# A change to a kernel

A Trainium2 kernel in raw Bass. Each change is traced through the code before it is run; then its result is given, and at the end why.

## The inputs

From the reference program:

~~~python
D_MODEL = 1024
BATCH = 1
SEQ = 1024
DEPTH = 2
CTX_LEN = 256
GRID_W = 64
F32 = jnp.float32
GLA_HEADS = 4
GLA_DK = 64
GLA_DV = 64
GLA_GATE_RANK = 16
GLA_GATE_NORM = 16.0
GLA_CHUNK = 64
DIFF_HEADS = 4
DIFF_DH = 32
DIFF_DV = 2 * DIFF_DH
SWA_HEADS = 8
SWA_KV_HEADS = 2
SWA_Q_PER_KV = SWA_HEADS // SWA_KV_HEADS
SWA_DH = 64
WINDOW = 128
BLOCK = 128
ROPE_BASE = 10000.0
GLA_QK_W = GLA_HEADS * GLA_DK
GLA_V_W = GLA_HEADS * GLA_DV
DIFF_QK_W = DIFF_HEADS * 2 * DIFF_DH
DIFF_V_W = DIFF_HEADS * DIFF_DV
SWA_Q_W = SWA_HEADS * SWA_DH
SWA_KV_W = SWA_KV_HEADS * SWA_DH
IN_SPLITS = (GLA_QK_W, GLA_QK_W, GLA_V_W, GLA_V_W, GLA_GATE_RANK, GLA_GATE_RANK,
             DIFF_QK_W, DIFF_QK_W, DIFF_V_W, SWA_Q_W, SWA_KV_W, SWA_KV_W)
IN_WIDTH = 2 * GLA_QK_W + 2 * GLA_V_W + 2 * GLA_GATE_RANK + 2 * DIFF_QK_W + DIFF_V_W + SWA_Q_W + 2 * SWA_KV_W
MIX_WIDTH = GLA_V_W + DIFF_V_W + SWA_Q_W
FFN_HIDDEN = ((8 * D_MODEL // 3 + 255) // 256) * 256
def setup_inputs(seed: int = 0) -> dict:
    key = jax.random.key(seed)
    ks = jax.random.split(key, 20)
    D = D_MODEL
    def nrm(k, shape, s):
        return jax.random.normal(k, shape, F32) * s
    return {
        'x': nrm(ks[0], (BATCH, SEQ, D), 1.0),
        'c': nrm(ks[1], (BATCH, D), 1.0),
        'ctx': nrm(ks[2], (BATCH, CTX_LEN, D), 1.0),
        'c_ctx': nrm(ks[3], (D,), 1.0),
        'w_ada': nrm(ks[4], (DEPTH, D, 6 * D), 0.5 * D ** -0.5),
        'b_ada': nrm(ks[5], (DEPTH, 6 * D), 0.02),
        'w_in': nrm(ks[6], (DEPTH, D, IN_WIDTH), D ** -0.5),
        'w_gla_gate': nrm(ks[7], (DEPTH, 2, GLA_GATE_RANK, GLA_QK_W), GLA_GATE_RANK ** -0.5),
        'b_gla_gate': nrm(ks[8], (DEPTH, 2, GLA_QK_W), 0.1),
        'gla_norm_g': 1.0 + nrm(ks[9], (DEPTH, GLA_DV), 0.02),
        'diff_lambda': nrm(ks[10], (DEPTH, 4, DIFF_DH), 0.1),
        'diff_norm_g': 1.0 + nrm(ks[11], (DEPTH, DIFF_DV), 0.02),
        'swa_sink': nrm(ks[12], (DEPTH, SWA_HEADS), 0.5),
        'w_out': nrm(ks[13], (DEPTH, MIX_WIDTH, D), MIX_WIDTH ** -0.5 * DN_BETA),
        'ln_g': 1.0 + nrm(ks[14], (DEPTH, 2, D), 0.02),
        'ln_b': nrm(ks[15], (DEPTH, 2, D), 0.02),
        'w_ffn_gate': nrm(ks[16], (DEPTH, D, FFN_HIDDEN), D ** -0.5),
        'w_ffn_up': nrm(ks[17], (DEPTH, D, FFN_HIDDEN), D ** -0.5),
        'w_ffn_down': nrm(ks[18], (DEPTH, FFN_HIDDEN, D), FFN_HIDDEN ** -0.5 * DN_BETA),
    }
def setup_inputs(seed=0):
    import zlib
    import numpy as np
    out = dict(_drawn_inputs(seed))
    spreads = {}
    factors = {'ctx': 5.035,
     'b_ada': 4.993,
     'w_gla_gate': 7.588,
     'b_gla_gate': 8.0,
     'gla_norm_g': 51.24,
     'diff_lambda': 8.0,
     'diff_norm_g': 44.266,
     'swa_sink': 200.0}
    for name, (base, spread) in spreads.items():
        noise = np.random.default_rng([zlib.crc32(name.encode()), seed]).standard_normal(out[name].shape)
        drawn = base * np.exp(spread * noise) if base else spread * noise
        out[name] = __import__('jax').numpy.asarray(drawn.astype(out[name].dtype))
    for name, factor in factors.items():
        out[name] = (out[name] * factor).astype(out[name].dtype)
    return out
~~~

## The kernel

This version passes the check below. Parts that the changes do not touch are left out, as marked.

~~~python
import math
from contextlib import ExitStack
import concourse.bass as bass
import concourse.mybir as mybir
F32 = mybir.dt.float32
F32R = mybir.dt.float32r
I32 = mybir.dt.int32
ALU = mybir.AluOpType
ACT = mybir.ActivationFunctionType
AX = mybir.AxisListType
P = 128
LAYERS = 2
D = 1024
KT = D // P
N_CTX, N_LAT = 256, 1024
T = N_CTX + N_LAT
CTX_TILES, LAT_TILES = N_CTX // P, N_LAT // P
TILES = CTX_TILES + LAT_TILES
BANK = 512
# ... lines 20 to 27 left out
T_GQ, T_GK, T_GO = 0, 2, 4
T_DQ, T_DK, T_SQ, T_SK = 6, 8, 10, 14
IN_TILES = 15
PLAIN_TILES = 6
IN_ORDER = [T_GK, T_GK + 1, T_GQ, T_GQ + 1, T_GO] + list(range(T_DQ, IN_TILES)) + [T_GO + 1]
# ... lines 33 to 40 left out
CH = 128
NCH = T // CH
LEVELS = [64, 32, 16, 8, 4, 2, 1]
DIFF_HEADS, DIFF_DH = 4, 32
EARLY_HEADS = 3
SWA_HEADS, SWA_Q_PER_KV, SWA_DH = 8, 4, 64
# ... lines 47 to 63 left out
        self.r, self.units, self.before = r, units, before
# ... lines 65 to 78 left out
def allocators(nc, ctx, phase):
    def sb(name, shape, dt=F32):
        return ctx.enter_context(nc.sbuf_tensor(name, shape, dt))
    def ps(name, shape):
        return ctx.enter_context(nc.psum_tensor(name, shape, F32))
    def sem(name):
        return nc.alloc_semaphore(phase + name)
# ... lines 86 to 90 left out
def projection_weights(nc, ctx, layer, ring=None):
    sb, _, sem = allocators(nc, ctx, f"in_w{layer}_")
    nm = f"in_w{layer}_"
# ... lines 94 to 101 left out
    sb, _, sem = allocators(nc, ctx, f"ring{layer}_")
# ... lines 103 to 109 left out
def first_norm(nc, t, res):
    with nc.cleanup_on_exit(), ExitStack() as ctx:
        sb, ps, sem = allocators(nc, ctx, "first_")
# ... lines 113 to 158 left out
        def _(sp):
# ... lines 160 to 162 left out
            def load_chunk(c):
# ... lines 164 to 166 left out
                for j in range(4):
                    part = slice(c * BANK + j * P, c * BANK + (j + 1) * P)
# ... lines 169 to 295 left out
def norm_tiles(nc, t, res, kind, layer, tiles, last):
    with nc.cleanup_on_exit(), ExitStack() as ctx:
        sb, ps, sem = allocators(nc, ctx, f"norm_{kind}{layer}_")
        nm = f"norm_{kind}{layer}_"
# ... lines 300 to 328 left out
            mix_stored = [(outproj["stored"][s], 32 * ((len(tiles) + 1 - s) // 2)) for s in range(2)]
# ... lines 330 to 368 left out
        def chunk(i, u):
            if kind == "input" and isinstance(i, int) and i + u // 2 == 0:
                return 1, bass.ds((i * 2 + u) * BANK, BANK)
            return (layer if kind == "input" else layer + 1), bass.ds(i * 2 * BANK + (u + 2) * BANK, BANK)
# ... lines 373 to 596 left out
        def _(pool):
# ... lines 598 to 602 left out
            for st in streams:
                for dst, at in ((shift, next_mod[1]), (scale, next_mod[2])):
                    pool.dma_start(dst[:, st, :], t["mod"][next_mod[0], 1 - st, at * D:(at + 1) * D].rearrange("(k p) -> p k", p=P)).then_inc(columns_in, 16)
# ... lines 606 to 619 left out
def input_projection(nc, t, res, layer, begun, loaded):
    with nc.cleanup_on_exit(), ExitStack() as ctx:
        sb, ps, sem = allocators(nc, ctx, f"in{layer}_")
        nm = f"in{layer}_"
# ... lines 624 to 626 left out
        stage = sb(nm + "stage", [P, 2, T])
        swap = sb(nm + "swap", [P, 2, N_LAT])
        tables = sb(nm + "tables", [P, 2, 2, N_LAT])
# ... lines 630 to 636 left out
        ghi = sb(nm + "ghi", [P, 2, BANK], F32R)
        glo = sb(nm + "glo", [P, 2, BANK], F32R)
        acc = ps(nm + "acc", [P, 6, BANK])
        GL = ps(nm + "gate_logits", [P, 2, BANK])
        GATE_PAIRS = TILES // 2
# ... lines 642 to 650 left out
        min_done, g_done, ghi_done, glo_done, g_out = sem("min_done"), sem("g_done"), sem("ghi_done"), sem("glo_done"), sem("g_out")
# ... lines 652 to 658 left out
        stored = [sem(f"stored{s}") for s in range(2)]
# ... lines 660 to 664 left out
        LAST = IN_TILES - 1
# ... lines 666 to 681 left out
        def plains(n, s):
            return sum(not IN_ROPE[i] for i in range(s, n, 2))
# ... lines 684 to 691 left out
        def _(sp):
            def load(n):
# ... lines 694 to 717 left out
            def store_gates(j):
                sp.wait_ge(glo_done, j + 1)
                for part, src in enumerate((ghi, glo)):
                    for c in range(2):
                        sp.dma_start(t["gates"][part, :, :, 2 * j + c, :], src[:, c, :].bitcast(F32).rearrange("p (h k) -> p h k", h=4)).then_inc(g_out, 16)
            def store_heads(n):
                m = ropes(n)
                sp.wait_ge(out_lo, m + 1)
                rows = slice((IN_ORDER[n] - PLAIN_TILES) * P, (IN_ORDER[n] - PLAIN_TILES + 1) * P)
# ... lines 727 to 729 left out
            for n in range(0 if not loaded else 2, 2):
                load(n)
# ... lines 732 to 734 left out
            for n in range(2, IN_TILES):
                load(n)
                if n == 5:
                    pass_ranks()
                if 0 <= n - 6 < GATE_PAIRS:
# ... lines 740 to 749 stand in the diff
            pool.memset(wg[:, :, :, :], 0.0).then_inc(wg_zero, 1)
            pool.wait_ge(wg_zero, 1)
            for n, base in enumerate((0, 64)):
# ... lines 753 to 757 left out
            for part in range(2):
                pool.dma_start(t["heads"][part, HEAD_SK:HEAD_SK + P, T:PAD_T], zero[:, :]).then_inc(pad_out, 16)
# ... lines 760 to 831 left out
        def _(act):
# ... lines 833 to 841 left out
            def evacuate(n, first, end):
                for c, (t0, tn) in list(enumerate(chunks_of(n)))[first:end]:
                    act.wait_ge(chunk_done, number[(n, c)] + 1)
                    act.copy(stage[:, n % 2, t0:t0 + tn], acc[:, bank(n, c), 0:tn]).then_inc(evacuated, 1)
            def free_stage(n):
                if n >= 2 and IN_ROPE[n - 2]:
                    act.wait_ge(out_lo, ropes(n - 1))
                elif n >= 2:
                    act.wait_ge(stored[n % 2], plains(n, n % 2) * 16)
            def finish_plain(n):
                s, rows = n % 2, slice(IN_ORDER[n] * P, (IN_ORDER[n] + 1) * P)
                free_stage(n)
                parts = len(chunks_of(n)) - 1 if n == LAST else len(chunks_of(n))
                evacuate(n, 0, parts)
                act.wait_ge(evacuated, number[(n, parts - 1)] + 1)
                if n == LAST:
                    first, last = chunks_of(n)[0], chunks_of(n)[-1]
                    a, b = first[0], chunks_of(n)[parts - 1][0] + chunks_of(n)[parts - 1][1]
                    act.dma_start(t["proj"][rows, a:b], stage[:, s, a:b]).then_inc(stored[s], 16)
# ... lines 861 to 867 stand in the diff
            def finish_rope(n):
                free_stage(n)
                evacuate(n, 0, len(chunks_of(n)))
# ... lines 871 to 899 left out
            def high_gates(j):
                act.wait_ge(g_done, j + 1)
                if j:
                    act.wait_ge(g_out, 64 * j)
                    act.wait_ge(glo_done, j)
                act.copy(ghi[:, :, :], gate[:, :, :]).then_inc(ghi_done, 1)
# ... lines 906 to 908 left out
            for u in units:
# ... lines 910 to 916 left out
                if u + 2 < IN_TILES:
                    split(u + 2)
                if u == 0:
                    split_values("B")
                if 0 <= u - FIRST_GATE < GATE_PAIRS:
# ... lines 922 to 928 stand in the diff
        def _(dve):
            def gates(j):
                dve.wait_ge(logits, j + 1)
                dve.wait_ge(abs_done, j + 1)
                if j == 0:
                    for s in range(2, 4):
                        dve.wait_ge(v_out[s], 16 * TILES // 2)
                else:
                    dve.wait_ge(glo_done, j)
                dve.tensor_scalar(gate[:, :, :], GL[:, :, :], 0.0, None, ALU.min).then_inc(min_done, 1)
                dve.wait_ge(min_done, j + 1)
                dve.wait_ge(log_done, j + 1)
                dve.tensor_tensor(gate[:, :, :], gate[:, :, :], absx[:, :, :], ALU.subtract).then_inc(g_done, 1)
                dve.wait_ge(ghi_done, j + 1)
                dve.tensor_tensor(glo[:, :, :], gate[:, :, :], ghi[:, :, :].bitcast(F32), ALU.subtract).then_inc(glo_done, 1)
            def rope(n):
                s, m, table = n % 2, ropes(n) + 1, 0 if IN_ORDER[n] < T_SQ else 1
                r = ropes(n) % 2
                a = first_column(n)
                x = stage[:, s, N_CTX:T]
# ... lines 949 to 954 left out
                dve.tensor_tensor(x, x, cos[:, table, :], ALU.mult).then_inc(cos_done, 1)
                dve.tensor_tensor(swap[:, r, :], swap[:, r, :], sin[:, table, :], ALU.mult).then_inc(sin_done, 1)
# ... lines 957 to 962 left out
                dve.tensor_copy(shi[:, a:T], stage[:, s, a:T]).then_inc(out_hi, 1)
                dve.wait_ge(out_hi, m)
                dve.tensor_tensor(slo[:, a:T], stage[:, s, a:T], shi[:, a:T].bitcast(F32), ALU.subtract).then_inc(out_lo, 1)
# ... lines 966 to 969 left out
            for u in range(IN_TILES):
                if IN_ROPE[u]:
                    rope(u)
                if 0 <= u - FIRST_GATE < GATE_PAIRS:
                    gates(u - FIRST_GATE)
def output_projection_buffers(nc, layer):
    nm = f"outproj{layer}_"
    sizes = [("wlo", [P, KT, D], F32R), ("whi", [P, KT, D], F32R), ("mix", [P, KT, P], F32), ("mhi", [P, 2, KT, P], F32R), ("mlo", [P, 2, KT, P], F32R)]
    start = (nc.sbuf_top - 4 * sum(math.prod(shape[1:]) for _, shape, _ in sizes)) // 64 * 64
    out, offset = {"start": start}, start
    for name, shape, dt in sizes:
        out[name] = nc.alloc_sbuf_tensor_at(nm + name, shape, dt, offset=offset)
        if name in ("mhi", "mlo"):
            out["ffn_w" + name[1:]] = nc.alloc_sbuf_tensor_at(nm + "ffn_w" + name[1:], [P, 2, D], dt, offset=offset)
        offset += 4 * math.prod(shape[1:])
    out["mhi_at"] = start + 4 * (2 * KT * D + KT * P)
    out["wraw"] = nc.alloc_sbuf_tensor_at(nm + "wraw", [P, KT, D], F32, offset=start)
    for name in ("w_hi", "lo_pool", "lo_dve", "mix_in", "mix_hi", "mix_lo"):
        out[name] = nc.alloc_semaphore(nm + name)
    out["w_in"] = [nc.alloc_semaphore(nm + f"w_in{j}") for j in range(KT // 2)]
    out["stored"] = [nc.alloc_semaphore(nm + f"stored{s}") for s in range(2)]
    return out
def pair_of_rows(j):
# ... lines 993 to 998 stand in the diff
    return {
        "start": nc.sbuf_base,
        "keys": sb(nm + "keys", [96, 2 * EARLY_HEADS, T], F32R),
# ... lines 1002 to 1011 left out
def load_differential_keys(sp, t, dst, h, done):
    rows = slice(HEAD_DK + 64 * h, HEAD_DK + 64 * h + 64)
    for j, part in enumerate((0, 1, 0)):
        sp.dma_start(dst[32 * j:32 * j + 32, :, :].bitcast(F32), t["heads"][part, rows, 0:T].rearrange("(a p) n -> p a n", p=32)).then_inc(done, 16)
def load_differential_queries(sp, t, dst, column, done):
    for j, part in enumerate((0, 0, 1)):
        sp.dma_start(dst[32 * j:32 * j + 32, :, :].bitcast(F32),
                     t["heads"][part, HEAD_DQ:HEAD_DQ + 2 * P, bass.ds(column, P)].rearrange("(a p) n -> p a n", p=32)).then_inc(done, 16)
def gated_linear_attention(nc, t, res, layer, tiles):
    with nc.cleanup_on_exit(), ExitStack() as ctx:
        sb, ps, sem = allocators(nc, ctx, f"gla{layer}_")
        nm = f"gla{layer}_"
        ident = res["ident"]
        H, STEPS, RING = 4, 5, 3
        NS = H * STEPS
        HALF = P // 2
        BACK = [1, 0] + list(range(NCH - 1, 1, -1))
# ... lines 1029 to 1039 stand in the diff
        side = sb(nm + "side", [P, 2])
        XAB = sb(nm + "XAB", [P, 2, 2, T])
        A = sb(nm + "A", [P, 2, NCH, P])
        V = sb(nm + "V", [P, NCH, 2 * P])
        KT_ = sb(nm + "KeT", [P, NCH, P])
        S = sb(nm + "S", [P, 2, NCH, HALF])
        dec = sb(nm + "dec", [P, 2, NCH])
        masks = sb(nm + "masks", [P, 5, P], I32)
        out, stored = res["early"]["mixed"], res["early"]["gla_stored"]
        go = sb(nm + "go", [P, 2, T])
        zero = sb(nm + "zero", [P, BANK], F32R)
        normg = sb(nm + "normg", [P, 1])
        block_mean = sb(nm + "block_mean", [P, P])
# ... lines 1053 to 1064 stand in the diff
        unit_done, act_took, dve_took, bank_left = sem("unit_done"), sem("act_took"), sem("dve_took"), sem("bank_left")
        silu_done, gate_ready, squared, rs_done, og_done = (
            sem("silu_done"), sem("gate_ready"), sem("squared"), sem("rs_done"), sem("og_done"))
        block = ctx.enter_context(nc.Block())
        proj = t["proj"]
# ... lines 1070 to 1073 left out
        for g in range(NS):
# ... lines 1075 to 1080 left out
            elif p == 1:
                plan(("level", h, 0), "act", 2)
                plan(("states", h), "dve", NCH - 1)
# ... lines 1084 to 1091 left out
        for name, engine in ((("output", H - 1), "act"), (("mean", 1), "act"), (("root", 1), "dve")):
# ... lines 1093 to 1106 left out
        def levels_of(g):
            h, p = divmod(g, STEPS)
            return [] if p == 0 else list(range(2 * p - 2, min(2 * p, len(LEVELS))))
        def x_before(g):
            return sum(len(levels_of(j)) or 1 for j in range(g))
# ... lines 1112 to 1115 left out
        def level_number(h, l):
            return h * len(LEVELS) + l
        def fslot(s, c):
            return U[:, s, c * HALF:(c + 1) * HALF]
        def bslot(s, c):
            return U[:, s, 3 * BANK - T // 2 + c * HALF:3 * BANK - T // 2 + (c + 1) * HALF]
        def chunk(c):
            return slice(c * P, (c + 1) * P)
        def halves(ap, m):
            return ap.rearrange("p (n h m) -> p n h m", h=2, m=m)
        UP, DOWN = slice(0, HALF), slice(HALF, P)
# ... lines 1127 to 1141 stand in the diff
            for half in range(2):
# ... lines 1143 to 1148 stand in the diff
                gates(h)
                sp.wait_ge(unit_done, made(("diagonal", h - 2)))
                sp.wait_ge(x_dve, x_count(h - 2, len(LEVELS) - 1))
                sp.wait_ge(x_pool, x_count(h - 2, len(LEVELS) - 1))
                keys_and_queries(h)
# ... lines 1154 to 1157 left out
            for i in range(2):
                sp.wait_ge(dve_took, taken(("root", i)))
                sp.dma_start(t["mix"][i * P:(i + 1) * P, t0:], out[:, i, t0:]).then_inc(stored, 16)
        @block.gpsimd
        def _(pool):
# ... lines 1163 to 1167 left out
            pool.memset(side[UP, 0:1], 1.0).then_inc(side_set, 1)
# ... lines 1169 to 1172 left out
            def decays(h):
                ends = E[:, h * STEPS % 2, 0, :].rearrange("p (c n) -> p c n", n=P)[:, :, P - 1]
                if h >= 2:
                    pool.wait_ge(dve_took, taken(("states", h - 2)))
                if h:
                    pool.wait_ge(x_pool, x_before(h * STEPS))
                pool.tensor_copy(dec[UP, h % 2, 1:9], ends[UP, 1:9]).then_inc(dec_done, 1)
# ... lines 1180 to 1184 left out
            for g in range(NS):
                h, p = divmod(g, STEPS)
                pool.wait_ge(e_done, first_piece[g + 1])
                if p == 0:
                    pool.wait_ge(kq_in[h % 2], 64 * (h // 2 + 1))
# ... lines 1190 to 1202 stand in the diff
                if g >= NS or k >= len(pieces[g]):
                    return
                h, p = divmod(g, STEPS)
# ... lines 1206 to 1208 left out
                    pe.wait_ge(e_done, q - 1)
                if p == 0 and k == 0:
                    pe.wait_ge(g_in[h], 32)
# ... lines 1212 to 1219 stand in the diff
                if n >= 2:
                    pe.wait_ge(act_took if taker[n - 2][0] == "act" else dve_took, taken(order[n - 2]))
                return n % 2
            def keys(h):
                s = slot(("keys", h))
                pe.wait_ge(x_dve, ab_count(h))
                pe.wait_ge(x_pool, ab_count(h))
                for c in range(NCH):
                    if c == 8:
                        pe.wait_ge(bank_left, left(("keys", h)) + 1)
                    pe.transpose(fslot(s, c), XAB[UP, h % 2, 1, chunk(c)], ident[UP, UP])
                    mm = pe.transpose(bslot(s, c), XAB[DOWN, h % 2, 0, chunk(c)], ident[DOWN, DOWN])
# ... lines 1232 to 1234 left out
            def diagonal(h):
                s = slot(("diagonal", h))
                for c in range(C0, C0 + NA // 2):
# ... lines 1238 to 1244 stand in the diff
            def states(h):
                s = slot(("states", h))
                pe.wait_ge(act_took, taken(("keys", h)))
                if h == 0:
                    pe.wait_ge(load["v"], 16)
                for j in range(NCH - 1):
                    for rows, c in ((UP, j), (DOWN, BACK[j])):
                        mm = pe.matmul(U[rows, s, j * HALF:(j + 1) * HALF], KT_[:, c, rows], V[:, c, h * HALF:(h + 1) * HALF], start=True, stop=True)
                mm.then_inc(unit_done, 1)
            def level(h, l):
                s = slot(("level", h, l))
                v = level_number(h, l)
                pe.wait_ge(x_dve, x_count(h, l))
                pe.wait_ge(x_pool, x_count(h, l))
                pe.wait_ge(key_part, 2 * (v + 1))
                for c in ASKED:
                    mm = pe.matmul(U[:, s, chunk(c)], XK[:, v % 2, chunk(c)], X[:, v % RING, chunk(c)], start=True, stop=True)
                mm.then_inc(unit_done, 1)
            def output(h):
                s = slot(("output", h))
                pe.wait_ge(act_took, taken(("level", h, 1)))
                pe.wait_ge(dve_took, taken(("level", h, len(LEVELS) - 1)))
# ... lines 1267 to 1289 left out
            def mean(i):
                s = slot(("mean", i))
                pe.wait_ge(squared, i + 1)
                pe.wait_ge(load["bm"], 16)
# ... lines 1294 to 1304 left out
            pe.wait_ge(tables_set, 2)
# ... lines 1306 to 1340 left out
        def _(act):
            def exponential(g, k):
# ... lines 1343 to 1346 left out
                if k == 0 and g >= 2:
                    act.wait_ge(x_dve, x_before(g - 1))
                    act.wait_ge(x_pool, x_before(g - 1))
# ... lines 1350 to 1352 left out
                if g % STEPS == 4:
                    act.activation(E[:, g % 2, 0, c0 * P:(c0 + n) * P], DP[:, q % 2, 0:n * P], ACT.Exp, scale=1.0 / GATE_NORM).then_inc(e_done, 1)
# ... lines 1355 to 1357 left out
            def take_output(h):
                act.wait_ge(unit_done, made(("output", h)))
                rows = slice(HALF * (h % 2), HALF * (h % 2) + HALF)
                act.activation(out[rows, h // 2, t0:], U[rows, at[("output", h)] % 2, t0:T], ACT.Copy, scale=0.125).then_inc(act_took, 1)
            def take_keys(h):
# ... lines 1363 to 1366 left out
                act.copy(KT_[:, :, UP], U[:, s, 0:T // 2].rearrange("p (c n) -> p c n", n=HALF)).then_inc(act_took, 1)
                act.copy(KT_[:, :, DOWN], U[:, s, 3 * BANK - T // 2:3 * BANK].rearrange("p (c n) -> p c n", n=HALF)).then_inc(act_took, 1)
            def take_level(h, l):
                m, s = LEVELS[l], at[("level", h, l)] % 2
                act.wait_ge(unit_done, made(("level", h, l)))
                act.wait_ge(dve_took, taken(("diagonal", h)))
                u = U[:, s, t0:T].rearrange("p (c n) -> p c n", n=P)
                for n in range(HALF // m):
                    lo, hi = slice(2 * m * n, 2 * m * n + m), slice(2 * m * n + m, 2 * m * n + 2 * m)
                    act.copy(A[lo, h % 2, C0:, hi], u[lo, :, hi]).then_inc(act_took, 1)
                    act.copy(A[hi, h % 2, C0:, lo], u[hi, :, lo]).then_inc(act_took, 1)
            def key_parts(g, k):
                if g >= NS or k >= len(levels_of(g)):
                    return
                h, l = g // STEPS, levels_of(g)[k]
                m, v = LEVELS[l], level_number(h, l)
                if v == 0:
                    act.wait_ge(side_set, 3)
                act.wait_ge(x_pool, x_count(h, l))
                act.wait_ge(x_dve, x_count(h, l))
                if v >= 2:
                    act.wait_ge(unit_done, made(("level",) + divmod(v - 2, len(LEVELS))))
                for half in range(2):
                    act.activation(halves(XK[:, v % 2, t0:], m)[:, :, half, :], halves(X[:, v % RING, t0:], m)[:, :, half, :],
                                   ACT.Copy, scale=side[:, half:half + 1]).then_inc(key_part, 1)
            def take_mean(i):
                act.wait_ge(unit_done, made(("mean", i)))
                act.activation(sd[:, i, 2 * C0:], U[:, at[("mean", i)] % 2, 2 * C0:2 * NCH], ACT.Sqrt, bias=eps[:, 0:1]).then_inc(act_took, 1)
            def squares(i):
# ... lines 1396 to 1398 left out
                act.activation(square[:, t0:], out[:, i, t0:], ACT.Square).then_inc(squared, 1)
# ... lines 1400 to 1402 left out
            for g in range(NS):
# ... lines 1404 to 1424 left out
                if h == 0 and p == 4:
                    act.wait_ge(load["go"], 16)
                    act.activation(go[:, :, :], go[:, :, :], ACT.Silu).then_inc(silu_done, 1)
            take_output(H - 1)
            squares(1)
# ... lines 1430 to 1437 stand in the diff
                if g >= NS:
                    return
                h, p = divmod(g, STEPS)
                ls = levels_of(g)
                if k >= max(1, len(ls)):
                    return
                dve.wait_ge(e_done, first_piece[g + 1])
                if p == 0:
# ... lines 1446 to 1459 stand in the diff
                if h >= 2:
                    dve.wait_ge(unit_done, made(("output", h - 2)))
                dve.scalar_tensor_tensor(A[:, h % 2, C0:, :], U[:, s, t0:T].rearrange("p (c n) -> p c n", n=P), 2.0,
                                         ident[:, :].rearrange("p (a n) -> p a n", a=1).to_broadcast([P, NA, P]), ALU.mult, ALU.mult).then_inc(dve_took, 1)
            def take_states(h):
# ... lines 1465 to 1469 left out
                for j in range(NCH - 1):
                    if j:
                        dve.wait_ge(dve_took, taken(("states", h)) - NCH + 1 + j)
                    dve.scalar_tensor_tensor(S[:, r, j + 1, :], S[:, r, j, :], dec[:, r, j:j + 1], U[:, s, j * HALF:(j + 1) * HALF],
                                             ALU.mult, ALU.add).then_inc(dve_took, 1)
            def take_level(h, l):
# ... lines 1476 to 1480 left out
                mask = masks[:, l - 2:l - 1, :].to_broadcast([P, NA, P])
                dve.copy_predicated(A[:, h % 2, C0:, :], mask, U[:, s, t0:T].rearrange("p (c n) -> p c n", n=P)).then_inc(dve_took, 1)
            def gate_output(i):
# ... lines 1484 to 1486 left out
                dve.tensor_tensor(out[:, i, t0:], out[:, i, t0:], go[:, i, t0:], ALU.mult).then_inc(og_done, 1)
# ... lines 1488 to 1490 left out
            def take_root(i):
                dve.wait_ge(unit_done, made(("root", i)))
                dve.wait_ge(og_done, i + 1)
                dve.tensor_tensor(out[:, i, t0:], out[:, i, t0:], U[:, at[("root", i)] % 2, t0:T], ALU.mult).then_inc(dve_took, 1)
            weigh(0, 0)
            for g in range(NS):
                h, p = divmod(g, STEPS)
                weigh(g + 1, 0)
                if p == 0:
                    weigh(g + 1, 1)
                    if h == 0:
                        dve.wait_ge(kq_in[0], 64)
                        dve.wait_ge(load["mask"], 16)
# ... lines 1504 to 1513 left out
                if h == 1 and p == 0:
                    dve.wait_ge(silu_done, 1)
                    dve.wait_ge(load["g"], 32)
                    dve.tensor_scalar(go[:, :, :], go[:, :, :], normg[:, 0:1], None, ALU.mult).then_inc(gate_ready, 1)
# ... lines 1518 to 1527 left out
    sb, _, sem = allocators(nc, ctx, f"local{layer}_")
    nm = f"local{layer}_"
# ... lines 1530 to 1539 left out
def load_local_queries(sp, t, local, b, tile):
    for part in range(2):
        sp.dma_start(local["qhl"][64 * part:64 * part + 64, b % Q_RING, :, :].bitcast(F32),
                     t["heads"][part, HEAD_SQ:HEAD_SQ + 4 * P, tile * P:(tile + 1) * P].rearrange("(a p) n -> p a n", p=64)).then_inc(local["tile_in"][b % Q_RING], 16)
# ... lines 1544 to 1547 left out
        rows = slice(64 * half, 64 * half + 64)
# ... lines 1549 to 1552 left out
def sliding_window_attention(nc, t, res, layer, tiles):
    with nc.cleanup_on_exit(), ExitStack() as ctx:
        sb, ps, sem = allocators(nc, ctx, f"swa{layer}_")
        nm = f"swa{layer}_"
        ident = res["ident"]
        H, J = SWA_HEADS, SWA_Q_PER_KV
        LAG, RING, PTS = 2, 3, 9
# ... lines 1560 to 1592 left out
        stored = outproj["stored"]
# ... lines 1594 to 1629 left out
        def _(sp):
            def load_chunk(n):
# ... lines 1632 to 1637 left out
                for j in range(4):
                    part = slice(c * BANK + j * P, c * BANK + (j + 1) * P)
                    sp.dma_start(B[32 * j:32 * j + 2, n % AR, :], t["b_ada"][l:l + 1, part].to_broadcast([2, P])).then_inc(w_in[n % AR], 16)
            sp.wait_ge(c_set, 2)
            for b, tile in enumerate(tiles):
                if b >= Q_RING:
                    sp.wait_ge(scores, (b - Q_RING + 1) * H)
# ... lines 1645 to 1654 left out
            sp.wait_ge(stored[0], 32)
# ... lines 1656 to 1752 left out
        def _(act):
# ... lines 1754 to 1771 left out
            def output(b):
                act.wait_ge(pv_done, weighed_before(first_turn[2 * b + 2] - 1))
                if b >= 2:
                    act.wait_ge(stored[b % 2], 32 * (b // 2))
                act.copy(oT[:, b % 2, :], O[:, b % 2, :]).then_inc(o_done, 1)
            def store_chunk(n):
                l, c = chunks[n]
                act.wait_ge(row_done, n + 1)
                for j in range(4):
                    part = slice(c * BANK + j * P, c * BANK + (j + 1) * P)
                    act.dma_start(t["mod"][l, :, part], R[32 * j:32 * j + 2, n % AR, :]).then_inc(row_out[n % AR], 16)
            def store(b):
                tile = groups[2 * b][1]
                act.wait_ge(o_done, b + 1)
                for g in range(2):
                    rows = slice(4 * P + g * 256, 4 * P + g * 256 + 256)
                    act.dma_start(t["mix"][rows, tile * P:(tile + 1) * P].rearrange("(j p) n -> p j n", p=64),
                                  oT[64 * g:64 * g + 64, b % 2, :].rearrange("p (j n) -> p j n", j=J)).then_inc(stored[b % 2], 16)
# ... lines 1790 to 1870 left out
def differential_attention(nc, t, res, layer, tiles):
    with nc.cleanup_on_exit(), ExitStack() as ctx:
        sb, ps, sem = allocators(nc, ctx, f"diff{layer}_")
        nm = f"diff{layer}_"
        ident = res["ident"]
        H = DIFF_HEADS
# ... lines 1877 to 1883 left out
        t0, tn = tiles[0] * P, len(tiles) * P
# ... lines 1885 to 1905 left out
        E = sb(nm + "e", [P, 4, 2, T])
        W = sb(nm + "w", [P, 4, T])
        WT = sb(nm + "wT", [P, 2, T])
        oT, stored = early["mixed"], early["diff_stored"]
# ... lines 1910 to 1912 left out
        k_in = early["k_in"] + [sem(f"k_in{h}") for h in range(EARLY_HEADS, H)]
# ... lines 1914 to 1926 left out
        def done(i, u):
# ... lines 1928 to 1943 left out
        def _(sp):
            def body(i, first):
                for s in range(2):
                    if not first:
                        sp.wait_ge(scores, 2 * (done(i, s * H + H - 1) - UN))
# ... lines 1949 to 1957 left out
            for i in range(2):
                sp.wait_ge(normed, i + 1)
                sp.dma_start(t["mix"][(2 + i) * P:(3 + i) * P, t0:t0 + tn], oT[:, i, t0:t0 + tn]).then_inc(stored, 16)
        @block.tensor
        def _(pe):
# ... lines 1963 to 1967 left out
            def score(i, r, c):
                h = r % H
                wait_count(pe, exp_done, 2 * (done(i, r) - 1) + c - 1)
# ... lines 1971 to 1974 left out
            def step(i, r, live):
                if live(0):
                    if r % H == 0:
                        pe.wait_ge(q_in[r // H], (i - first_pair) * 48 + 48)
                    if isinstance(i, int):
                        pe.wait_ge(k_in[r % H], 48)
                    score(i, r, 0)
                if live(REST) and not is_ctx(i):
                    u = r - REST
                    pe.wait_ge(copied[0], done(i, u))
                    turn(i, u, 2)
                if live(WEIGH):
# ... lines 1987 to 1989 left out
                    pe.wait_ge(copied[1], done(i, u) + (1 if live(REST) else 0))
                    pe.wait_ge(copied[0], done(i, u))
                    wait_count(pe, o_done, done(i, u) - 1)
# ... lines 1993 to 2139 left out
def swiglu(nc, t, res, layer, last):
    with nc.cleanup_on_exit(), ExitStack() as ctx:
        sb, ps, sem = allocators(nc, ctx, f"ffn{layer}_")
        nm = f"ffn{layer}_"
# ... lines 2144 to 2153 left out
        NT = len(normed_tiles)
        left_tiles = [tt for t0, tn in passes[1] for tt in range(t0 // P, (t0 + tn) // P)]
        NL = len(left_tiles)
# ... lines 2157 to 2190 left out
        UP = ps(nm + "up", [P, 2, BANK])
# ... lines 2192 to 2239 left out
        assert hidden_at(G, 0) not in (hidden_at(G - 1, 0), hidden_at(G - 1, 1))
# ... lines 2241 to 2246 left out
        GATE, UPPER, DOWN = (0, 2), (1, 3), (4, 5)
# ... lines 2248 to 2266 left out
        def _(sp):
# ... lines 2268 to 2290 left out
            def load_late_constants():
                for dst, at in ((late_shift, 3), (late_scale, 4)):
                    sp.dma_start(dst[:, :], t["mod"][layer, 0, at * D:(at + 1) * D].rearrange("(k p) -> p k", p=P)).then_inc(late_in, 16)
# ... lines 2294 to 2459 left out
        def _(pool):
# ... lines 2461 to 2482 left out
            if not last:
                for st in range(2):
                    for dst, at in ((shift, 0), (scale, 1)):
                        pool.dma_start(dst[:, st, :], t["mod"][layer + 1, 1 - st, at * D:(at + 1) * D].rearrange("(k p) -> p k", p=P)).then_inc(const_in, 16)
# ... lines 2487 to 2517 left out
        def _(pe):
# ... lines 2519 to 2527 left out
            def gate_and_up(q, f):
                for j, bank, done, freed in ((GATE[f], GT, gate_done, silu_done), (UPPER[f], UP, up_done, mul_done)):
# ... lines 2530 to 2533 left out
                    for c, (t0, tn) in enumerate(chunks_of(q, f)):
# ... lines 2535 to 2540 left out
                        mm.then_inc(done, 1)
# ... lines 2542 to 2614 left out
        def _(dve):
# ... lines 2616 to 2661 left out
            def shifted(k):
# ... lines 2663 to 2665 left out
                done = left_last if last and k == NT + NL - 1 else h_done
                dve.scalar_tensor_tensor(y, y, rstd[:, 0:1], lnb[:, :], ALU.mult, ALU.add).then_inc(done, 1)
# ... lines 2668 to 2670 left out
            def multiply(q, f):
                for c, (t0, tn) in enumerate(chunks_of(q, f)):
# ... lines 2673 to 2675 left out
                    dve.tensor_tensor(sg[:, n % 2, 0:tn], UP[:, n % 2, 0:tn], sg[:, n % 2, 0:tn], ALU.mult).then_inc(mul_done, 1)
# ... lines 2677 to 2798 left out
def build(nc, t):
    with ExitStack() as outer:
        outer.enter_context(nc.allow_non_contiguous_dma(reason="columns of modulation and gate biases: a few KB"))
        ident = outer.enter_context(nc.sbuf_tensor("ident", [P, P], F32))
        res = {"ident": ident, "silu_c": outer.enter_context(nc.sbuf_tensor("silu_c", [P, KT, 2], F32))}
        with nc.cleanup_on_exit(), ExitStack() as ctx:
            ident_in = nc.alloc_semaphore("ident_in")
# ... lines 2806 to 2808 left out
                sp.dma_start(ident[:, :], t["ident"]).then_inc(ident_in, 16)
                sp.wait_ge(ident_in, 16)
        def operand(ctx, name):
# ... lines 2812 to 2817 stand in the diff
            if layer == 0:
                with ExitStack() as ctx:
                    operand(ctx, "first")
                    with nc.cleanup_on_exit(), ExitStack() as inner:
# ... lines 2822 to 2847 left out
def constants():
# ... lines 2849 to 2851 left out
    bm = np.zeros((P, P), f)
# ... lines 2853 to 2855 left out
    rows = N_LAT // grid_w
# ... lines 2857 to 2859 left out
    for which, dim in enumerate((DIFF_DH, SWA_DH)):
# ... lines 2861 to 2888 left out
def kernel(x, c, ctx, c_ctx, w_ada, b_ada, w_in, w_gla_gate, b_gla_gate, gla_norm_g, diff_lambda,
# ... lines 2890 to 2897 left out
    gq, gk, gv, go, z, _, dq, dk, dv, sq, sk, sv = [np.arange(a, b) for a, b in zip(at[:-1], at[1:])]
# ... lines 2899 to 2925 left out
    for name, shape in (("mod", (LAYERS, 2, ADA)), ("proj", (IN_TILES * P, PAD_T)), ("mix", (D, T)), ("h_mid", (T, D)), ("h_next", (T, D))):
# ... lines 2927 to 2929 left out
    t["gates"] = nc.dram_tensor("gates_scratch", (2, P, 4, NCH, P), F32, kind="Internal").ap()
# ... lines 2931 to 2935 left out
~~~

## The check

Each version is built for the chip and then run in the instruction-level simulator with its race detector on. The run must end, and the outputs must be finite and agree with the reference within bounds. A version can fail by a data race, a semaphore race, a deadlock, NaN or inf, wrong values, a read of memory that it has not written, or a refusal by the build. The simulator fills memory that was never written with NaN and refuses most reads of bytes that still belong to an earlier tile.

## Change 1, to the kernel above

~~~diff
--- before.py
+++ after.py
@@ -740,10 +740,14 @@
                     store_gates(n - 6)
                 if n >= 3 and IN_ROPE[n - 3]:
                     store_heads(n - 3)
+            sp.wait_ge(g_out, 64 * GATE_PAIRS)
+            for s in range(2):
+                sp.wait_ge(stored[s], 32)
+            load_first_head(sp, t, res["head"][layer])
             for n in range(IN_TILES - 3, IN_TILES):
                 if IN_ROPE[n]:
                     store_heads(n)
-            sp.wait_ge(g_out, 64 * GATE_PAIRS)
+            sp.wait_ge(res["head"][layer]["kq_in"], 64)
             sp.wait_ge(stored_hl, 32 * ropes(IN_TILES))
         @block.gpsimd
         def _(pool):
@@ -861,7 +865,7 @@
                     evacuate(n, parts, parts + 1)
                     act.wait_ge(evacuated, number_of_last(n) + 1)
                     a, b = last[0], last[0] + last[1]
-                    act.dma_start(t["proj"][rows, a:b], stage[:, s, a:b]).then_inc(stored[s], 16)
+                    act.dma_start(t["proj"][rows, a:b], stage[:, s, a:b]).then_inc(res["head"][layer]["go_out"], 16)
                 else:
                     a = first_column(n)
                     act.dma_start(t["proj"][rows, a:T], stage[:, s, a:T]).then_inc(stored[s], 16)
@@ -922,7 +926,7 @@
                     log_of_gates(u - FIRST_GATE)
                     high_gates(u - FIRST_GATE)
             for s in range(2):
-                act.wait_ge(stored[s], 16 * (plains(IN_TILES, s) + (1 if s == LAST % 2 else 0)))
+                act.wait_ge(stored[s], 16 * plains(IN_TILES, s))
             for s in range(len(vstage)):
                 act.wait_ge(v_out[s], 16 * TILES // 2)
         @block.vector
@@ -993,6 +997,30 @@
     return slice(2 * j, 2 * j + 2)
 def low_part_done(out, k):
     return (out["lo_pool"], k // 2 + 1) if k < KT // 2 else (out["lo_dve"], k // 2 - 1)
+def first_head_buffers(nc, layer):
+    nm = f"head{layer}_"
+    tables = 2 + len(LEVELS)
+    sizes = [("kq", [P, 2, T], F32), ("ghi", [P, NCH, P], F32R), ("glo", [P, NCH, P], F32R), ("lv", [P, T], F32)]
+    start = (nc.sbuf_top - 4 * sum(math.prod(shape[1:]) for _, shape, _ in sizes)) // 64 * 64
+    out, offset = {"start": start, "tables": tables}, start
+    for name, shape, dt in sizes:
+        out[name] = nc.alloc_sbuf_tensor_at(nm + name, shape, dt, offset=offset)
+        offset += 4 * math.prod(shape[1:])
+    for name in ("kq_in", "g_in", "lv_in", "go_out"):
+        out[name] = nc.alloc_semaphore(nm + name)
+    return out
+def load_gates(sp, t, h, ghi, glo, done):
+    for part, dst in enumerate((ghi, glo)):
+        sp.dma_start(dst.bitcast(F32), t["gates"][part, :, h, :, :]).then_inc(done, 16)
+def load_keys_and_queries(sp, t, h, kq, done):
+    for rows, a, b in ((slice(0, 64), T_GK, T_GQ), (slice(64, P), T_GQ, T_GK)):
+        for which, tile in ((0, a), (1, b)):
+            sp.dma_start(kq[rows, which, :], t["proj"][tile * P + h * 64:tile * P + (h + 1) * 64, 0:T]).then_inc(done, 16)
+def load_first_head(sp, t, head):
+    tables = head["tables"]
+    sp.dma_start(head["lv"][:, 0:tables * P].rearrange("p (l n) -> p l n", n=P), t["gla_levels"]).then_inc(head["lv_in"], 16)
+    load_gates(sp, t, 0, head["ghi"][:, :, :], head["glo"][:, :, :], head["g_in"])
+    load_keys_and_queries(sp, t, 0, head["kq"], head["kq_in"])
 def early_buffers(nc, ctx, layer):
     sb, _, sem = allocators(nc, ctx, f"early{layer}_")
     nm = f"early{layer}_"
@@ -1029,11 +1057,12 @@
         C0 = CTX_TILES if layer == LAYERS - 1 else 0
         ASKED = range(C0, NCH)
         NA, t0 = NCH - C0, C0 * P
-        square = sb(nm + "square", [P, T])
+        head = res["head"][layer]
+        square = head["lv"]
         lv = sb(nm + "levels", [P, 2 + len(LEVELS), P], F32R)
-        ghi = sb(nm + "ghi", [P, 2, NCH, P], F32R)
-        glo = sb(nm + "glo", [P, 2, NCH, P], F32R)
-        kq = sb(nm + "kq", [P, 2, 2, T])
+        ghi = [head["ghi"], sb(nm + "ghi", [P, NCH, P], F32R)]
+        glo = [head["glo"], sb(nm + "glo", [P, NCH, P], F32R)]
+        kq = [head["kq"], sb(nm + "kq", [P, 2, T])]
         E = sb(nm + "E", [P, 2, 2, T])
         X = sb(nm + "X", [P, RING, T])
         XK = sb(nm + "XK", [P, 2, T])
@@ -1053,12 +1082,13 @@
         eps = sb(nm + "eps", [P, 1])
         sd = sb(nm + "sd", [P, 2, 2 * NCH])
         rs = sb(nm + "rs", [P, 2, 2 * NCH])
+        assert nc.sbuf_base <= head["start"]
         U = ps(nm + "unit", [P, 2, 3 * BANK])
         DP = ps(nm + "dist", [P, 2, BANK])
-        load = {n: sem(f"gla_{n}_in") for n in ("lv", "v", "mask", "go", "g", "bm")}
-        g_in = [sem(f"g_in{h}") for h in range(H)]
-        kq_in = [sem(f"kq_in{s}") for s in range(2)]
-        tables, tables_set = 2 + len(LEVELS), sem("tables_set")
+        load = {n: sem(f"gla_{n}_in") for n in ("v", "mask", "go", "g", "bm")}
+        g_in = [head["g_in"]] + [sem(f"g_in{h}") for h in range(1, H)]
+        kq_in = [head["kq_in"], sem("kq_in1")]
+        tables, tables_set = head["tables"], sem("tables_set")
         zeroed, eps_set = sem("zeroed"), sem("eps_set")
         d_done, e_done, x_dve, x_pool, dec_done = sem("d_done"), sem("e_done"), sem("x_dve"), sem("x_pool"), sem("dec_done")
         side_set, key_part = sem("side_set"), sem("key_part")
@@ -1127,15 +1157,9 @@
         @block.sync
         def _(sp):
             def gates(h):
-                for part, dst in enumerate((ghi, glo)):
-                    sp.dma_start(dst[:, h % 2, :, :].bitcast(F32), t["gates"][part, :, h, :, :]).then_inc(g_in[h], 16)
-            sp.dma_start(X[:, 2, 0:tables * P].rearrange("p (l n) -> p l n", n=P), t["gla_levels"]).then_inc(load["lv"], 16)
-            gates(0)
+                load_gates(sp, t, h, ghi[h % 2][:, :, :], glo[h % 2][:, :, :], g_in[h])
             def keys_and_queries(h):
-                for rows, a, b in ((UP, T_GK, T_GQ), (DOWN, T_GQ, T_GK)):
-                    for which, tile in ((0, a), (1, b)):
-                        sp.dma_start(kq[rows, h % 2, which, :], proj[tile * P + h * HALF:tile * P + (h + 1) * HALF, 0:T]).then_inc(kq_in[h % 2], 16)
-            keys_and_queries(0)
+                load_keys_and_queries(sp, t, h, kq[h % 2], kq_in[h % 2])
             sp.dma_start(V[:, :, :], t["vals"][0:T, V_GLA:V_GLA + 2 * P].rearrange("(c p) f -> p c f", p=P)).then_inc(load["v"], 16)
             sp.dma_start(masks[:, :, :], t["gla_masks"]).then_inc(load["mask"], 16)
             sp.dma_start(block_mean[:, :], t["block_mean"]).then_inc(load["bm"], 16)
@@ -1143,6 +1167,7 @@
                 sp.dma_start(normg[half * 64:(half + 1) * 64, :], t["gla_norm_g"][layer].rearrange("(p a) -> p a", a=1)).then_inc(load["g"], 16)
             gates(1)
             keys_and_queries(1)
+            sp.wait_ge(head["go_out"], 16)
             sp.dma_start(go[:, :, :], proj[T_GO * P:(T_GO + 2) * P, 0:T].rearrange("(i p) n -> p i n", p=P)).then_inc(load["go"], 16)
             for h in range(2, H):
                 sp.wait_ge(d_done, first_piece[(h - 1) * STEPS])
@@ -1190,13 +1215,13 @@
                     if h >= 2:
                         pool.wait_ge(unit_done, made(("output", h - 2)))
                     decays(h)
-                    pool.tensor_tensor(XAB[:, h % 2, 1, :], E[:, g % 2, 1, :], kq[:, h % 2, 0, :], ALU.mult).then_inc(x_pool, 1)
+                    pool.tensor_tensor(XAB[:, h % 2, 1, :], E[:, g % 2, 1, :], kq[h % 2][:, 0, :], ALU.mult).then_inc(x_pool, 1)
                 for l in levels_of(g):
                     m, v = LEVELS[l], level_number(h, l)
                     if v >= RING:
                         pool.wait_ge(unit_done, made(("level",) + divmod(v - RING, len(LEVELS))))
                     pool.tensor_tensor(halves(X[:, v % RING, t0:], m)[:, :, 0, :], halves(E[:, g % 2, l % 2, t0:], m)[:, :, 0, :],
-                                       halves(kq[:, h % 2, 0, t0:], m)[:, :, 0, :], ALU.mult).then_inc(x_pool, 1)
+                                       halves(kq[h % 2][:, 0, t0:], m)[:, :, 0, :], ALU.mult).then_inc(x_pool, 1)
         @block.tensor
         def _(pe):
             def distances(g, k):
@@ -1212,8 +1237,8 @@
                 for a, c in enumerate(pieces[g][k]):
                     piece = DP[:, q % 2, a * w:(a + 1) * w]
                     table = lv[:, :, :].rearrange("p l n -> p (l n)")[:, 2 * p * P:2 * p * P + w]
-                    pe.matmul(piece, ghi[:, h % 2, c, :], table, start=True, stop=False)
-                    mm = pe.matmul(piece, glo[:, h % 2, c, :], table, start=False, stop=True)
+                    pe.matmul(piece, ghi[h % 2][:, c, :], table, start=True, stop=False)
+                    mm = pe.matmul(piece, glo[h % 2][:, c, :], table, start=False, stop=True)
                 mm.then_inc(d_done, 1)
             def slot(name):
                 n = at[name]
@@ -1238,7 +1263,7 @@
                     if c == 4:
                         pe.wait_ge(bank_left, left(("diagonal", h)) + 1)
                     for rows, c_ in ((UP, c), (DOWN, c + NA // 2)):
-                        mm = pe.matmul(U[:, s, chunk(c_)], kq[rows, h % 2, 0, chunk(c_)], kq[rows, h % 2, 1, chunk(c_)], start=True, stop=True)
+                        mm = pe.matmul(U[:, s, chunk(c_)], kq[h % 2][rows, 0, chunk(c_)], kq[h % 2][rows, 1, chunk(c_)], start=True, stop=True)
                     if c == (3 if C0 else 2):
                         mm.then_inc(bank_left, 1)
                 mm.then_inc(unit_done, 1)
@@ -1430,8 +1455,8 @@
             take_mean(1)
         @block.vector
         def _(dve):
-            dve.wait_ge(load["lv"], 16)
-            dve.tensor_copy(lv[:, :, :], X[:, 2, 0:tables * P].rearrange("p (l n) -> p l n", n=P)).then_inc(tables_set, 1)
+            dve.wait_ge(head["lv_in"], 16)
+            dve.tensor_copy(lv[:, :, :], head["lv"][:, 0:tables * P].rearrange("p (l n) -> p l n", n=P)).then_inc(tables_set, 1)
             dve.wait_ge(zeroed, 2)
             dve.tensor_copy(zero[:, :].rearrange("p (c n) -> p c n", n=HALF), S[:, 0, 0:BANK // HALF, :]).then_inc(tables_set, 1)
             def weigh(g, k):
@@ -1446,14 +1471,14 @@
                     dve.wait_ge(kq_in[h % 2], 64 * (h // 2 + 1))
                     if h >= 2:
                         dve.wait_ge(unit_done, made(("output", h - 2)))
-                    dve.tensor_tensor(XAB[:, h % 2, 0, :], E[:, g % 2, 0, :], kq[:, h % 2, 1, :], ALU.mult).then_inc(x_dve, 1)
+                    dve.tensor_tensor(XAB[:, h % 2, 0, :], E[:, g % 2, 0, :], kq[h % 2][:, 1, :], ALU.mult).then_inc(x_dve, 1)
                 else:
                     l = ls[k]
                     m, v = LEVELS[l], level_number(h, l)
                     if v >= RING:
                         dve.wait_ge(unit_done, made(("level",) + divmod(v - RING, len(LEVELS))))
                     dve.tensor_tensor(halves(X[:, v % RING, t0:], m)[:, :, 1, :], halves(E[:, g % 2, l % 2, t0:], m)[:, :, 1, :],
-                                      halves(kq[:, h % 2, 1, t0:], m)[:, :, 1, :], ALU.mult).then_inc(x_dve, 1)
+                                      halves(kq[h % 2][:, 1, t0:], m)[:, :, 1, :], ALU.mult).then_inc(x_dve, 1)
             def take_diagonal(h):
                 s = at[("diagonal", h)] % 2
                 dve.wait_ge(unit_done, made(("diagonal", h)))
@@ -2812,6 +2837,7 @@
             res["uhi"] = ctx.enter_context(nc.sbuf_tensor(name + "_uhi", [P, KT, T], F32R))
             res["ulo"] = ctx.enter_context(nc.sbuf_tensor(name + "_ulo", [P, KT, T], F32R))
         everything = list(range(TILES))
+        res["head"] = [first_head_buffers(nc, layer) for layer in range(LAYERS)]
         for layer in range(LAYERS):
             last = layer == LAYERS - 1
             tiles = everything[CTX_TILES:] if last else everything
~~~

### Trace

1. The hunks, in order.
 - Input projection, sync: adds waits on `g_out` and `stored[0..1]`, then `load_first_head`; the final `g_out` wait becomes a wait on `kq_in`.
 - Input projection, act: the last store of `LAST` increments `go_out` instead of `stored[s]`, and the closing wait drops its `+ 1`.
 - New helpers: `first_head_buffers` (kq, ghi, glo, lv at fixed addresses below `sbuf_top`, four semaphores) and three load functions.
 - GLA allocations: `square` becomes `head["lv"]`; ghi, glo and kq become two-element lists; an assert is added; `load`, `g_in`, `kq_in` and `tables` are rebound.
 - GLA sync: the head-0 loads are removed, and a `go_out` wait precedes the `go` load.
 - GLA pool, PE and DVE: reindexed to `kq[h % 2][...]` and the like; the table copy reads `head["lv"]`.
 - Build: `res["head"]` is created for both layers.

2. Does `stored[s] >= 32` mean the right rows are in `proj`? `IN_ORDER` is [2, 3, 0, 1, 4, 6..14, 5]. Slot 0 carries n = 0 (tile 2, GK), 2 (tile 0, GQ), 4 and 14; slot 1 carries n = 1 and 3. Could the store of n = 4 supply part of the 32? `free_stage(4)` makes act wait `stored[0] >= plains(4, 0) * 16` = 32 before it even refills the stage, so n = 4 is issued only after 0 and 2 have landed. Likewise n = 2 waits for 16. Head 0 needs rows of tiles 2 and 0, both in slot 0. Closed by `free_stage`.

3. Counts at the end of act. `plains(15, 0)` counts 0, 2, 4, 14, which is 4, so the wait is for 64. The increments are 3 × 16 plus the first store of n = 14, which is 64. Slot 1 has 32 against 2 × 16. The old 80 was 64 plus the last piece, which now goes to `go_out`. The counts agree and neither wait can hang.

4. Can the new sync waits deadlock? `store_gates(n - 6)` runs for n = 6..10, all five pairs, each adding 4 × 16 = 64, so 320 is reached from DMAs already issued by sync. The `stored` waits depend on n = 0..3, early work. `load_first_head` and `store_heads` for n = 12 and 13 now come after these waits, and none of the awaited events depends on them. No cycle arises. The gates in DRAM are complete before `load_gates` reads them.

5. Head semaphores. `kq_in[0]` gets four DMAs for head 0 (64) and four for head 2 (128); consumers wait `64 * (h // 2 + 1)`. `g_in[0]` gets two, 32, as PE expects. `lv_in` gets 16, as DVE expects. Each layer has its own set, allocated in `build`. No closing wait names `g_in` or `lv_in`, but their destinations are head buffers and their readers wait. Sound.

6. Reindexing. `kq[h % 2][rows, 0, chunk(c_)]` has the same shape as the old four-index view. Head 2 overwrites `kq[0]` after the kept waits on `("diagonal", 0)`, `x_dve` and `x_pool`. `square` aliases lv: DVE reads the tables at its start, `tables_set` gates PE, and `squares` comes after outputs that derive from that PE work. The transfer of lv is [P, 9 × 128 = 1152] within T = 1280. Legal and ordered.

7. Space. The head block takes 10240 + 5120 + 5120 + 5120 = 25600 bytes per partition. The GLA loses exactly 5120 (square) + 5120 + 5120 + 10240 = 25600. Its total is unchanged apart from rounding down to 64, and the assert guards it. Does the input projection also stay below `head["start"]`? No assert is added there, and several of its sizes are not printed, so that point stays open.

8. What protects the source of the moved store? The line is `act.dma_start(t["proj"][rows, a:b], stage[:, s, a:b]).then_inc(...["go_out"], 16)`, with s = 0 and the last chunk. `stage` is `sb(nm + "stage", [P, 2, T])`, owned by the input projection's ExitStack and released when that function returns. Act formerly waited for 80 on `stored[0]`, covering this read. Now it waits for 64, which this DMA does not feed. Sync's closing waits are `kq_in` and `stored_hl`, neither of which counts it. The visible `go_out` wait is in the next phase's sync stream.

9. Could the phase boundary itself order it? Engines reaching the end of a block means the instruction was issued; the Trainium skill's DMA page says the data is known to have landed only when the completion semaphore has its full increment. The explicit closing waits on `stored`, `v_out` and `stored_hl` serve that purpose for the other stores. What an exit of `cleanup_on_exit` adds is not printed.

10. Which GLA writes precede the `go_out` wait? Sync issues V, masks, block_mean, normg, `gates(1)` and `keys_and_queries(1)` before it. ACT writes E after PE's distances, while DVE and pool write XAB and X after `e_done` and `kq_in`; none waits for `go_out`. Only the `go` load and its consumers follow it.

11. Do these overlap `stage`? The operands uhi and ulo, 8 × 1280 × 4 = 40960 bytes each, are allocated before the input projection, so `stage` lies above about 82000 bytes if they sit below it. After the phase, that space is reused. GLA tensors from lv to rs total about 138000 bytes and follow the early buffers, which start lower and include keys of 30720 and the mixed output. The GLA therefore covers most of the span up to the head block. E, X, XK, XAB, A and V, about 87000 bytes, sit in its middle, where `stage` probably was. Exact offsets depend on omitted lines; landing wholly inside `go` would be the safe case.

12. For contrast, the existing cross-phase stores of the GLA and differential outputs use `early["mixed"]`, a buffer outside the phase. The `go` store's source has no such lifetime.

13. Weighing. Counts, DRAM ordering, indexing and GLA space hold. The remaining fault is the last `proj` store reading `stage` while the GLA may write the reused bytes, with no semaphore between them; the unasserted head region in the input projection would be a hazard of the same kind. The forecast is a data race, with residual doubt about the unseen layout and block exit.

Verdict before the run: it fails with a data race (chance of passing: 32 in 100).

### Result

The version failed with a data race.

~~~text
RaceCondition: Single-core race (core 0)
WRITE(gla0_XK) without proper synchronization with prior op READ(in0_stage) that updates head0_go_out to 16, but this WRITE only waited on head0_go_out >= 0. The prior op is SDMA packets on HWDGE queue of Activation (qActDynamicHW) engines 0,1,2,3,4,5,6,7,8,9,10,11,12,13,14,15 (#26 on engine 0).
Prior Instruction I-2842 : ACT DMACopy wait:S[in0_evacuated]>=65 out=[dt.float32@proj_scratch_set+901120:[[1408, 128], [1, 256]]] in=[dt.float32@in0_stage_set:[[2560, 128], [1, 256]]] queue=qActDynamicHW mode=Copy oob_is_err=True cce_op=AluOpType.bypass single_packet=False ant_dge_precooked=True  update:S[head0_go_out]+=16
Current Instruction I-4615 : ACT Activation wait:S[gla0_x_dve]>=2 out=[dt.float32@gla0_XK_set:[[2560, 128], [128, 10], [1, 64]]] in=[dt.float32@gla0_X_set:[[3840, 128], [128, 10], [1, 64]], 0, dt.float32@gla0_side_set:[[2, 128], [1, 1]], 0] func=ActivationFunctionType.Copy  update:S[gla0_key_part]++1
~~~

## Trying a fix

Step 8 found it: the `go_out` store (I-2842) may still be reading `in0_stage` when ACT's I-4615, counted by `gla0_key_part`, writes `gla0_XK` over those bytes. ACT's closing waits can cover it again: other engines also reuse that space.

~~~diff
--- before.py
+++ after.py
@@ -928,4 +928,5 @@
             for s in range(2):
                 act.wait_ge(stored[s], 16 * plains(IN_TILES, s))
+            act.wait_ge(res["head"][layer]["go_out"], 16)
             for s in range(len(vstage)):
                 act.wait_ge(v_out[s], 16 * TILES // 2)
~~~

One DMA per layer adds 16 to that layer's `go_out`, and ACT issues it before the new wait, so the count is met without a cycle. The `stage` read then ends before the input projection does, as in the version before the change, while the early loads of head 0 stay. No space total changes. The remaining risk is a second fault hidden so far: layer 1's layout around `head["start"]`, or a later phase's use of the top of SBUF. A pass is likely. Chance of passing: 86 in 100.

The patched version passed the check.

The run confirms that a wait before the input projection ends orders the read of `stage`; the patched version was not run on a chip. It cures the fault with more order than needed: the GLA's start can no longer overlap the `go_out` store, and sync's later `go_out` wait is already met. A wait on ACT before its first `XK` write would be narrower; whether it would be enough depends on that left-out layout. "Other engines also reuse that space" is a guess, since the message names only ACT's write of `XK` and the lines that place the buffers are left out.

## Why change 1 failed

The rule comes from the Trainium skill's DMA page: of the values of a DMA's semaphore, only the full completion increment means that all its data has landed, so here the source of the `go_out` store must stay untouched until then. Before the change, `+ (1 if s == LAST % 2 else 0)` in ACT's closing wait held `stage` for this read. A chip could store overwritten bytes into the `T_GO + 1` rows if the DMA ran late (not run).

The trace in hindsight. The forecast before the first run was right, by the real cause. Step 8 decided it; step 10 showed that no GLA compute engine waits for `go_out`. One sentence is false: step 10 ends that only the `go` load and its consumers follow the `go_out` wait, but sync's loads for heads 2 and 3 and its `mix` stores come after it too; the forecast does not rest on it. The recounts agree: 64 against the old 80, 320 for `g_out`, 25600 bytes on both sides, 138144 for "about 138000" and 87040 for "about 87000".

Step 11's placement of `stage` rested on left-out lines and was marked so; the message settles it for the bytes that were read. Step 9 left the block exit open; the race shows that it did not order this pair. Step 7's doubt about the head region did not show as a fault: the patched version keeps that layout and passed in the simulator.

To carry over. When a DMA's completion is moved to a new semaphore whose wait sits in a later phase, check who may reuse the DMA's source buffer: the writes of each engine that land on those bytes must be ordered after the DMA's read of them, for instance by that semaphore, besides the reader of the destination, which needs the data landed. A wait before the buffer is released does this for all of them, provided that each of those engines is ordered after that wait, as in the patched version here.
